# Reordering of the first weight splits on ScalarE and VectorE in the opening, and filler matmuls on TensorE between the first two modulation quarters

A Trainium2 kernel in raw Bass, reviewed for correctness before it was run.

## The reference

~~~python
import math
import jax, jax.numpy as jnp
from jax import lax
import numpy as np
D_MODEL = 1024
BATCH = 1
SEQ = 512
DEPTH = 2
GRID_W = 64
CTX_LEN = 256
N_EVEN = (DEPTH + 1) // 2
N_ODD = DEPTH // 2
EPS = 1e-6
NA_HEADS = 8
NA_HEAD_DIM = 64
D_A = NA_HEADS * NA_HEAD_DIM
NA_WIN_H_MAX = 8
NA_WIN_W = 16
D_B = 512
CONV_WIDTH = 31
D_IN_AB = 3 * D_A + 2 * D_B
ML_HEADS = 8
ML_QK_DIM = 64
ML_V_DIM = 128
D_CQK = ML_HEADS * ML_QK_DIM
D_CV = ML_HEADS * ML_V_DIM
ML_SHORT_CONV = 5
ML_CHUNK = 128
D_IN_C = 2 * D_CQK + 2 * D_CV + 4 * ML_HEADS
ROPE_BASE = 10000.0
D_FF = ((math.ceil(8 * D_MODEL / 3) + 255) // 256) * 256
kernel_name = 'hybrid_na_conformer_mlstm_dit_block'
def rms_norm(x, g):
    xf = x.astype(jnp.float32)
    y = xf * lax.rsqrt(jnp.mean(xf * xf, axis=-1, keepdims=True) + EPS)
    return (y * g.astype(jnp.float32)).astype(x.dtype)
def layer_norm(x, g, b):
    xf = x.astype(jnp.float32)
    mu = jnp.mean(xf, axis=-1, keepdims=True)
    var = jnp.mean(jnp.square(xf - mu), axis=-1, keepdims=True)
    y = (xf - mu) * lax.rsqrt(var + EPS)
    return (y * g.astype(jnp.float32) + b.astype(jnp.float32)).astype(x.dtype)
def modulate(x, g, shift, scale):
    return rms_norm(x, g) * (1 + scale) + shift
def depthwise_conv(x, w, b):
    width = w.shape[0]
    pad = width // 2
    y = lax.conv_general_dilated(x, w[:, None, :].astype(x.dtype), window_strides=(1,),
                                 padding=[(pad, width - 1 - pad)],
                                 dimension_numbers=('NWC', 'WIO', 'NWC'),
                                 feature_group_count=x.shape[-1])
    return y + b
def rope_1d(xa, pos):
    nf = xa.shape[-1] // 2
    inv = ROPE_BASE ** (-jnp.arange(nf, dtype=jnp.float32) / nf)
    ang = pos.astype(jnp.float32)[:, None] * inv[None, :]
    cos = jnp.cos(ang)[None, :, None, :]
    sin = jnp.sin(ang)[None, :, None, :]
    x1 = xa[..., :nf].astype(jnp.float32)
    x2 = xa[..., nf:].astype(jnp.float32)
    return jnp.concatenate([x1 * cos - x2 * sin, x1 * sin + x2 * cos], axis=-1).astype(xa.dtype)
def axial_rope(x, row_pos, col_pos):
    half = x.shape[-1] // 2
    return jnp.concatenate([rope_1d(x[..., :half], row_pos), rope_1d(x[..., half:], col_pos)], axis=-1)
def swiglu(h, w_gate, w_up, w_down):
    return (jax.nn.silu(h @ w_gate) * (h @ w_up)) @ w_down
def neighbourhood_attention(q, k, v, k_ctx, v_ctx, rpb):
    B, T, H, dh = q.shape
    rows = T // GRID_W
    win_h = min(NA_WIN_H_MAX, rows)
    n_loc = win_h * NA_WIN_W
    qg = q.reshape(B, rows, GRID_W, H, dh)
    kg = k.reshape(B, rows, GRID_W, H, dh)
    vg = v.reshape(B, rows, GRID_W, H, dh)
    col = jnp.arange(GRID_W)
    c0 = jnp.clip(col - NA_WIN_W // 2, 0, GRID_W - NA_WIN_W)
    col_idx = c0[:, None] + jnp.arange(NA_WIN_W)[None, :]
    col_rel = col_idx - col[:, None] + (NA_WIN_W - 1)
    rpb_cols = rpb[:, :, col_rel]
    def row_block(r):
        r0 = jnp.clip(r - win_h // 2, 0, rows - win_h)
        q_r = lax.dynamic_index_in_dim(qg, r, axis=1, keepdims=False)
        k_rows = lax.dynamic_slice_in_dim(kg, r0, win_h, axis=1)
        v_rows = lax.dynamic_slice_in_dim(vg, r0, win_h, axis=1)
        k_win = k_rows[:, :, col_idx]
        v_win = v_rows[:, :, col_idx]
        s_loc = jnp.einsum('bchd,bacwhd->bhcaw', q_r, k_win).astype(jnp.float32)
        row_rel = r0 + jnp.arange(win_h) - r + (NA_WIN_H_MAX - 1)
        bias = jnp.take(rpb_cols, row_rel, axis=1).transpose(0, 2, 1, 3)
        s_loc = (s_loc + bias[None].astype(jnp.float32)).reshape(B, H, GRID_W, n_loc)
        s_ctx = jnp.einsum('bchd,bnhd->bhcn', q_r, k_ctx).astype(jnp.float32)
        p = jax.nn.softmax(jnp.concatenate([s_loc, s_ctx], axis=-1), axis=-1).astype(v.dtype)
        p_loc = p[..., :n_loc].reshape(B, H, GRID_W, win_h, NA_WIN_W)
        p_ctx = p[..., n_loc:]
        return (jnp.einsum('bhcaw,bacwhd->bchd', p_loc, v_win)
                + jnp.einsum('bhcn,bnhd->bchd', p_ctx, v_ctx))
    o = lax.map(row_block, jnp.arange(rows))
    return o.transpose(1, 0, 2, 3, 4).reshape(B, T, H * dh)
def na_conv_mixer(h_lat, h_ctx, w_in, q_g, k_g, rpb, conv_w, conv_b, ln_g, ln_b, w_out, ctx_out):
    def project(h):
        B, T, _ = h.shape
        q, k, v, u, gt = jnp.split(h @ w_in, [D_A, 2 * D_A, 3 * D_A, 3 * D_A + D_B], axis=-1)
        heads = lambda a: a.reshape(B, T, NA_HEADS, NA_HEAD_DIM)
        q = rms_norm(heads(q), q_g) * NA_HEAD_DIM ** -0.5
        k = rms_norm(heads(k), k_g)
        return q, k, heads(v), u * jax.nn.sigmoid(gt)
    def conv_module(glu):
        y = depthwise_conv(glu, conv_w, conv_b)
        return jax.nn.silu(layer_norm(y, ln_g, ln_b))
    qc, kc, vc, glu_c = project(h_ctx)
    ql, kl, vl, glu_l = project(h_lat)
    att_lat = neighbourhood_attention(ql, kl, vl, kc, vc, rpb)
    out_lat = jnp.concatenate([att_lat, conv_module(glu_l)], axis=-1) @ w_out
    out_ctx = None
    if ctx_out:
        B, N = qc.shape[:2]
        s = jnp.einsum('bnhd,bmhd->bhnm', qc, kc).astype(jnp.float32)
        p = jax.nn.softmax(s, axis=-1).astype(vc.dtype)
        att_c = jnp.einsum('bhnm,bmhd->bnhd', p, vc).reshape(B, N, D_A)
        out_ctx = jnp.concatenate([att_c, conv_module(glu_c)], axis=-1) @ w_out
    return out_lat, out_ctx
def mlstm_chunkwise(q, k, v, ig, lf, state, return_h):
    B, H, T, dk = q.shape
    L = min(ML_CHUNK, T)
    nc = T // L
    def chunks(a):
        a = a.astype(jnp.float32).reshape(a.shape[:2] + (nc, L) + a.shape[3:])
        return jnp.moveaxis(a, 2, 0)
    causal = jnp.tril(jnp.ones((L, L), dtype=bool))
    def step(carry, xs):
        S, n, m = carry
        qc, kc, vc, igc, lfc = xs
        b = jnp.cumsum(lfc, axis=-1)
        b_end = b[..., -1]
        w_end = b_end[..., None] - b + igc
        m_new = jnp.maximum(b_end + m, jnp.max(w_end, axis=-1))
        decay = jnp.exp(b_end + m - m_new)
        wk = jnp.exp(w_end - m_new[..., None])
        S_new = decay[..., None, None] * S + jnp.einsum('bhl,bhlk,bhlv->bhkv', wk, kc, vc)
        n_new = decay[..., None] * n + jnp.einsum('bhl,bhlk->bhk', wk, kc)
        if not return_h:
            return (S_new, n_new, m_new), None
        g = b + m[..., None]
        dmat = jnp.where(causal, b[..., :, None] - b[..., None, :] + igc[..., None, :], -jnp.inf)
        m_q = jnp.maximum(g, jnp.max(dmat, axis=-1))
        p = jnp.exp(dmat - m_q[..., None]) * jnp.einsum('bhik,bhjk->bhij', qc, kc)
        inter = jnp.exp(g - m_q)
        num = inter[..., None] * jnp.einsum('bhik,bhkv->bhiv', qc, S) + jnp.einsum('bhij,bhjv->bhiv', p, vc)
        den = inter * jnp.einsum('bhik,bhk->bhi', qc, n) + jnp.sum(p, axis=-1)
        h = num / jnp.maximum(jnp.abs(den), jnp.exp(-m_q))[..., None]
        return (S_new, n_new, m_new), h
    carry, h = lax.scan(step, state, (chunks(q), chunks(k), chunks(v), chunks(ig), chunks(lf)))
    if return_h:
        h = jnp.moveaxis(h, 0, 2).reshape(B, H, T, -1)
    return h, carry
def mlstm_mixer(h_lat, h_ctx, w_in, conv_w, conv_b, gate_b, norm_g, w_out, row_pos, col_pos, ctx_out):
    def project(h, use_rope):
        B, T, _ = h.shape
        qk, v, o, gates = jnp.split(h @ w_in, [2 * D_CQK, 2 * D_CQK + D_CV, 2 * D_CQK + 2 * D_CV], axis=-1)
        qk = jax.nn.silu(depthwise_conv(qk, conv_w, conv_b))
        q, k = jnp.split(qk, 2, axis=-1)
        q = q.reshape(B, T, ML_HEADS, ML_QK_DIM) * ML_QK_DIM ** -0.5
        k = k.reshape(B, T, ML_HEADS, ML_QK_DIM)
        if use_rope:
            q = axial_rope(q, row_pos, col_pos)
            k = axial_rope(k, row_pos, col_pos)
        v = v.reshape(B, T, ML_HEADS, ML_V_DIM)
        heads = lambda a: jnp.transpose(a, (0, 2, 1, 3))
        g = jnp.transpose(gates.astype(jnp.float32) + gate_b.astype(jnp.float32), (0, 2, 1))
        ig_f, ig_b, fg_f, fg_b = jnp.split(g, 4, axis=1)
        return (heads(q), heads(k), heads(v), o, ig_f, ig_b,
                jax.nn.log_sigmoid(fg_f), jax.nn.log_sigmoid(fg_b))
    rev = lambda a: jnp.flip(a, axis=2)
    qc, kc, vc, oc, igf_c, igb_c, lff_c, lfb_c = project(h_ctx, False)
    ql, kl, vl, ol, igf_l, igb_l, lff_l, lfb_l = project(h_lat, True)
    B, H = ql.shape[:2]
    zero = (jnp.zeros((B, H, ML_QK_DIM, ML_V_DIM), jnp.float32),
            jnp.zeros((B, H, ML_QK_DIM), jnp.float32),
            jnp.zeros((B, H), jnp.float32))
    hcf, st_f = mlstm_chunkwise(qc, kc, vc, igf_c, lff_c, zero, ctx_out)
    hcb, st_b = mlstm_chunkwise(rev(qc), rev(kc), rev(vc), rev(igb_c), rev(lfb_c), zero, ctx_out)
    hlf, _ = mlstm_chunkwise(ql, kl, vl, igf_l, lff_l, st_f, True)
    hlb, _ = mlstm_chunkwise(rev(ql), rev(kl), rev(vl), rev(igb_l), rev(lfb_l), st_b, True)
    def finish(h, o):
        Bh, Hh, T, dv = h.shape
        h = rms_norm(jnp.transpose(h, (0, 2, 1, 3)), norm_g.reshape(Hh, dv)).reshape(Bh, T, Hh * dv)
        return (h.astype(o.dtype) * jax.nn.sigmoid(o)) @ w_out
    out_lat = finish(hlf + rev(hlb), ol)
    out_ctx = finish(hcf + rev(hcb), oc) if ctx_out else None
    return out_lat, out_ctx
def setup_inputs(seed: int = 0) -> dict:
    key = jax.random.key(seed)
    ks = iter(jax.random.split(key, 40))
    nrm = lambda shape, s: jax.random.normal(next(ks), shape, jnp.float32) * s
    D = D_MODEL
    inp = {}
    inp['x'] = nrm((BATCH, SEQ, D), 1.0)
    inp['c'] = nrm((BATCH, D), 1.0)
    inp['ctx'] = nrm((BATCH, CTX_LEN, D), 1.0)
    inp['c_ctx'] = nrm((D,), 1.0)
    inp['ada_w'] = nrm((DEPTH, D, 6 * D), 0.5 * D ** -0.5)
    inp['ada_b'] = nrm((DEPTH, 6 * D), 0.02)
    inp['norm_mix_g'] = 1.0 + nrm((DEPTH, D), 0.02)
    inp['norm_ffn_g'] = 1.0 + nrm((DEPTH, D), 0.02)
    inp['ffn_w_gate'] = nrm((DEPTH, D, D_FF), D ** -0.5)
    inp['ffn_w_up'] = nrm((DEPTH, D, D_FF), D ** -0.5)
    inp['ffn_w_down'] = nrm((DEPTH, D_FF, D), D_FF ** -0.5)
    inp['ab_w_in'] = nrm((N_EVEN, D, D_IN_AB), D ** -0.5)
    inp['na_q_norm_g'] = 1.0 + nrm((N_EVEN, NA_HEAD_DIM), 0.02)
    inp['na_k_norm_g'] = 1.0 + nrm((N_EVEN, NA_HEAD_DIM), 0.02)
    inp['na_rpb'] = nrm((N_EVEN, NA_HEADS, 2 * NA_WIN_H_MAX - 1, 2 * NA_WIN_W - 1), 0.1)
    inp['conv_w'] = nrm((N_EVEN, CONV_WIDTH, D_B), CONV_WIDTH ** -0.5)
    inp['conv_b'] = nrm((N_EVEN, D_B), 0.02)
    inp['conv_ln_g'] = 1.0 + nrm((N_EVEN, D_B), 0.02)
    inp['conv_ln_b'] = nrm((N_EVEN, D_B), 0.02)
    inp['ab_w_out'] = nrm((N_EVEN, D_A + D_B, D), (D_A + D_B) ** -0.5)
    inp['ml_w_in'] = nrm((N_ODD, D, D_IN_C), D ** -0.5)
    inp['ml_conv_w'] = nrm((N_ODD, ML_SHORT_CONV, 2 * D_CQK), ML_SHORT_CONV ** -0.5)
    inp['ml_conv_b'] = nrm((N_ODD, 2 * D_CQK), 0.02)
    inp['ml_gate_b'] = jnp.concatenate([nrm((N_ODD, 2 * ML_HEADS), 0.1),
                                        3.0 + nrm((N_ODD, 2 * ML_HEADS), 0.5)], axis=-1)
    inp['ml_norm_g'] = 1.0 + nrm((N_ODD, D_CV), 0.02)
    inp['ml_w_out'] = nrm((N_ODD, D_CV, D), D_CV ** -0.5)
    return inp
def reference(x, c, ctx, c_ctx, ada_w, ada_b, norm_mix_g, norm_ffn_g, ffn_w_gate, ffn_w_up, ffn_w_down,
              ab_w_in, na_q_norm_g, na_k_norm_g, na_rpb, conv_w, conv_b, conv_ln_g, conv_ln_b, ab_w_out,
              ml_w_in, ml_conv_w, ml_conv_b, ml_gate_b, ml_norm_g, ml_w_out):
    T = x.shape[1]
    t = jnp.arange(T)
    row_pos = t // GRID_W
    col_pos = t % GRID_W
    s_lat = jax.nn.silu(c)
    s_ctx = jax.nn.silu(c_ctx)
    for l in range(DEPTH):
        last = l == DEPTH - 1
        j = l // 2
        mod_lat = (s_lat @ ada_w[l] + ada_b[l])[:, None, :]
        mod_ctx = s_ctx @ ada_w[l] + ada_b[l]
        sh1, sc1, g1, sh2, sc2, g2 = jnp.split(mod_lat, 6, axis=-1)
        csh1, csc1, cg1, csh2, csc2, cg2 = jnp.split(mod_ctx, 6, axis=-1)
        h_lat = modulate(x, norm_mix_g[l], sh1, sc1)
        h_ctx = modulate(ctx, norm_mix_g[l], csh1, csc1)
        if l % 2 == 0:
            out_lat, out_ctx = na_conv_mixer(h_lat, h_ctx, ab_w_in[j], na_q_norm_g[j], na_k_norm_g[j], na_rpb[j],
                                             conv_w[j], conv_b[j], conv_ln_g[j], conv_ln_b[j], ab_w_out[j],
                                             not last)
        else:
            out_lat, out_ctx = mlstm_mixer(h_lat, h_ctx, ml_w_in[j], ml_conv_w[j], ml_conv_b[j], ml_gate_b[j],
                                           ml_norm_g[j], ml_w_out[j], row_pos, col_pos, not last)
        x = x + g1 * out_lat
        x = x + g2 * swiglu(modulate(x, norm_ffn_g[l], sh2, sc2), ffn_w_gate[l], ffn_w_up[l], ffn_w_down[l])
        if not last:
            ctx = ctx + cg1 * out_ctx
            ctx = ctx + cg2 * swiglu(modulate(ctx, norm_ffn_g[l], csh2, csc2),
                                     ffn_w_gate[l], ffn_w_up[l], ffn_w_down[l])
    return x
_drawn_inputs = setup_inputs
def setup_inputs(seed=0):
    import zlib
    import numpy as np
    out = dict(_drawn_inputs(seed))
    spreads = {}
    factors = {'norm_mix_g': 8.0,
     'norm_ffn_g': 6.523,
     'na_q_norm_g': 8.0,
     'na_k_norm_g': 8.0,
     'na_rpb': 8.0,
     'conv_b': 8.0,
     'conv_ln_g': 24.254,
     'conv_ln_b': 25.829,
     'ml_conv_b': 64.0,
     'ml_norm_g': 64.0}
    for name, (base, spread) in spreads.items():
        noise = np.random.default_rng([zlib.crc32(name.encode()), seed]).standard_normal(out[name].shape)
        drawn = base * np.exp(spread * noise) if base else spread * noise
        out[name] = __import__('jax').numpy.asarray(drawn.astype(out[name].dtype))
    for name, factor in factors.items():
        out[name] = (out[name] * factor).astype(out[name].dtype)
    return out
~~~

## The kernel before

This version passed the check below.

Parts that the change does not touch are left out, as marked.

~~~python
import concourse.bass as bass
from concourse import mybir
from contextlib import ExitStack
import numpy as np
D = 1024
KT = D // 128
LAT, CTX = 512, 256
T = LAT + CTX
F = 2816
FT = F // 128
GD_END = 24
GROUPS = ((0, 6), (6, 6), (12, 6), (18, 4))
PLAIN = 2
PAIRS = tuple(f0 + nf - PLAIN for f0, nf in GROUPS)
FIRST = (0,) + PAIRS[:-1]
GRID = 64
ROWS = LAT // GRID
WIN = 16
TAPS = 31
MTAPS = 5
EPS = 1e-6
BIG = 1e30
CH = LAT // 128
NC = T // 128
R_V = 0
R_AB = R_V + 4
R_O0 = R_AB + 16
R_F0 = R_O0 + 8
R_ML = R_F0 + 2 * PLAIN + 32
R_GATE = R_ML + 16
R_O1 = R_GATE + 8
R_F1 = R_O1 + 8
NP = R_F1 + 2 * PLAIN + 32
NB = FT - PLAIN
NR = NP + 4 * NB
# ... lines 36 to 46 left out
BLOCK_AT = block_stream()
SPLIT_AT = {1: 1, 5: 2, 6: 3, 3: 4, 2: 5, 7: 6, 4: 7}
SM = {}
# ... lines 50 to 55 left out
NSM = _at
CN = {}
# ... lines 58 to 62 left out
NCN = _at
LOG_EXP = "natural_log_exp_and_others"
KB_OFF = (0, 64, 192, 320, 448)
VSLOT = {1: 0, 2: 1, 3: 2, 5: 3, 6: 4, 0: 5, 4: 6}
VPIECES = ((1, 64, 128), (2, 192, 128), (3, 320, 128), (5, 512, 128), (6, 640, 128), (0, 0, 64), (4, 448, 64))
# ... lines 68 to 74 left out
AB = tuple((x[0], int(x[1])) for x in "g0 u0 g1 u1 V0 q0 k0 g2 u2 V1 q1 k1 g3 u3 q2 k2 V2 q3 k3 V3".split())
AB_P = {x: p for p, x in enumerate(AB)}
AB_ROWS = tuple(R_V + hp if kind == "V" else R_AB + 4 * hp + "qkug".index(kind) for kind, hp in AB)
PRE = 10
NU = 24
SLOT_K = ((0, 3), (3, 6), (6, 8))
ADA_R = 8
LATE = {17: 0, 19: 1, 20: 2, 21: 3}
EARLY_K = {22: (0, 1), 23: (2,)}
TAIL = 17
# ... lines 85 to 92 left out
ORDER = ((4, 5, 0, 1, 2, 3), (5, 4, 3, 2, 1, 0))
STEP = ((2, 3, 4, 5), (5, 4, 3, 2))
NML = 24
WOVEN = 6
# ... lines 97 to 108 left out
def program(nc, A, out):
    f32, f32r = mybir.dt.float32, mybir.dt.float32r
    ACT, ALU, AX = mybir.ActivationFunctionType, mybir.AluOpType, mybir.AxisListType
    ctx = ExitStack()
    with ctx:
        def sb(name, shape, dt=f32):
            return ctx.enter_context(nc.sbuf_tensor(name, shape, dt))
        def sem(name):
            return ctx.enter_context(nc.semaphore(name))
        X = sb("X", [128, KT, T])
        with nc.sbuf_tensor("h_early", [128, 2, KT * T], f32) as h_early:
            pass
        h_hi, h_lo = sb("h_hi", [128, KT, T], f32r), sb("h_lo", [128, KT, T], f32r)
        with nc.sbuf_tensor("c_early", [128, 2, KT * T], f32) as c_early:
# ... lines 123 to 125 left out
        with nc.sbuf_tensor("w_early", [128, 2, 2048], f32) as w_early:
# ... lines 127 to 137 left out
        NSCR = 11200
        HALF = T // 2
        SUM_AT = 8 * HALF + 1408
        with nc.sbuf_tensor("scr", [128, NSCR], f32) as scr:
# ... lines 142 to 147 left out
        PS = ctx.enter_context(nc.psum_tensor("PS", [128, 8, 512], f32))
        PSf = PS[:, :, :].rearrange("p b n -> p (b n)")
        G = [PSf[:, 0:1024], PSf[:, 1024:2048]]
        x_spill = nc.dram_tensor("x_spill", (128, KT, LAT), f32, kind="Internal").ap()
# ... lines 152 to 186 left out
        GAP_R = {1: 0, 2: 8, 3: 10}
        GAP_W = {1: [adaw[:, 0], adaw[:, 1]] + [scr[:, 1536 + 1024 * i:2560 + 1024 * i] for i in range(6)],
                 2: [adaw[:, 0], adaw[:, 1]] + [scr[:, b:b + 1024] for b in (2048, 3072, 4096, 5120, 6912, 7936)],
                 3: [adaw[:, 0]] + [scr[:, 1536 + 1024 * i:2560 + 1024 * i] for i in range(7)]}
        GAP_ROWS = {1: 7680, 2: 8960, 3: 8704}
        GAP_BANK = {1: (4, 5), 2: (1, 0), 3: (4, 5)}
# ... lines 193 to 196 left out
        SUMS = [[tw[:, x, y] for y in range(2)] for x in range(2)] + [[h_hi[:, 0:4, HALF:T], h_lo[:, 0:4, HALF:T]]]
        SUMS += [[v[:, 6:8].rearrange("p a (b n) -> p (a b) n", b=2) for v in (c_hi, c_lo)]]
        SUM_RAW = (four(tw_raw[:, 0, 1]), four(tw_raw[:, 1, 1]), b12, four(c_early[:, 1, 6 * T:8 * T]))
        B11, B21, B22 = ([x[:, a:a + 4, b:b + HALF] for x in (h_hi, h_lo)] for a, b in ((0, 0), (4, 0), (4, HALF)))
        MOVING = (B11, SUMS[2], SUMS[1], B21, SUMS[0], SUMS[3], B22)
        LH = LAT // 2
# ... lines 203 to 210 left out
        SLOTS = [[x[:, j, a:a + 4] for x in (w_hi, w_lo)] for j in range(2) for a in (0, 4)]
        SLOTS += [[slot4[:, 0], slot4[:, 1]]]
        BLOCK_SLOT = (0, 1, 2, 3, 4, 2, 3)
        BLOCK_BANK = (0, 1, 2, 3, 5, 6, 7)
# ... lines 215 to 240 left out
        SPAN = LAT + CTX + 30
# ... lines 242 to 267 left out
        BX = (0, 448, 960)
# ... lines 269 to 274 left out
        LATE_W = ([late[:, i] for i in range(4)], [adaw[:, 0], adaw[:, 1], late2[:, 0], late2[:, 1]])
# ... lines 276 to 385 left out
        NORM_T = (T, T, T, LAT)
# ... lines 387 to 390 left out
        H_AT, R_AT = (0, 8, 24, 40), (0, 1, 3, 5)
# ... lines 392 to 414 left out
        def _(sp):
# ... lines 416 to 418 left out
            for i in range(4):
                for c in range(2):
                    src = A["ada"][8 * c + 2 * i:8 * c + 2 * i + 2].rearrange("a p n -> p a n")
                    sp.dma_start(ada_w0[i][:, 2 * c:2 * c + 2], src).then_inc(s_ada0[i], 16)
                if i == 0:
                    sp.dma_start(const[:, 0:128], A["const"][:, 0:128]).then_inc(s_ident, 16)
# ... lines 425 to 452 left out
            R = R_F0 + 2 * PLAIN
# ... lines 454 to 479 left out
            R = R_F1 + 2 * PLAIN
# ... lines 481 to 505 left out
        def _(pool):
# ... lines 507 to 578 left out
            for n in range(16):
                hp, h, d = unit_of(n)
                H = 2 * hp + h
# ... lines 582 to 592 left out
            nc.gpsimd.tensor_tensor(SUM_RAW_1[2], e22, e12, ALU.subtract).then_inc(s_tsp, 1)
        def split_hi(act, half, j, first=False, tiles=KT):
            act.wait_ge(s_raw[j], 16 * half + 16)
            if not first:
                act.wait_ge(s_gemm, 2 * half + (j - 1))
            nc.scalar.activation(w_hi[:, j, 0:tiles], raw[:, j].rearrange("p (k n) -> p k n", k=KT)[:, 0:tiles],
                                 ACT.Copy).then_inc(s_hi, 1)
        def split_lo(dve, half, j, tiles=KT):
            dve.wait_ge(s_hi, 2 * half + (j + 1))
            nc.vector.tensor_tensor(w_lo[:, j, 0:tiles], raw[:, j].rearrange("p (k n) -> p k n", k=KT)[:, 0:tiles],
# ... lines 603 to 647 left out
        BOTH = ((0, LAT), (LAT, T))
        ONLY = ((0, LAT),)
        SSA = PSf[:, 2048:2048 + T]
        SSB = PSf[:, 3072:3072 + T]
        SSR = PSf[:, 1024:1024 + T]
# ... lines 653 to 660 left out
        OT = [PS[:, 6 if U < TAIL or U == NU - 1 else 2 + U % 2, 0:128] for U in range(NU)]
        ADP = [PSf[:, (4 + n % 2) * 512 + 8 * n:(4 + n % 2) * 512 + 8 * n + 8] for n in range(4)]
        ADM, ADL = PS[:, 7, 0:4], PS[:, 1, 384:392]
        ADQ = PSf[:, 5 * 512:5 * 512 + 8]
# ... lines 665 to 668 left out
        LAY_COLS = (BOTH, ONLY)
# ... lines 670 to 675 left out
        SSN = (SSA, SSB, SSB, SSB)
# ... lines 677 to 679 left out
        HT = [PS[:, 2 + o % 4, :] for o in range(8)]
        ALLG = PS[:, 6, 0:192].rearrange("p (x a h) -> p x a h", x=2 * NC, a=2)
        SH1, SC1, G1, SH2, SC2, G2 = (8 * i for i in range(6))
        NORM_SH = (SH1, SH2, 48 + SH1, 48 + SH2)
        NORM_SC = (SC1, SC2, 48 + SC1, 48 + SC2)
        XUP = {1: R_O0 + 8, 2: R_ML, 3: R_O1 + 8}
# ... lines 686 to 706 left out
        def _(act):
# ... lines 708 to 768 left out
            def ffn_first():
# ... lines 770 to 796 left out
                def ada_copy(r):
                    act.wait_ge(s_adm, 52 + 4 * r)
                    nc.scalar.activation(adr_f[:, 0:128], PS[:, 4, 0:128], ACT.Copy).then_inc(s_adr, 1)
                split_hi(act, half, 0)
                act.wait_ge(s_nwh, 16)
                gate_silu(half - 1)
                act.wait_ge(s_gf[1], half)
                hidden_hi(0)
                split_hi(act, half, 1)
                sum_hi(0)
                gate_silu(half)
# ... lines 808 to 813 left out
                for g, (f0, nf) in enumerate(GROUPS):
# ... lines 815 to 835 left out
                    act.wait_ge(s_bp, 7 * q + 2)
                    split_hi(act, R // 2, 0, tiles=nf)
                    act.wait_ge(s_bl, 7 * q + 7)
                    act.wait_ge(s_bp, 7 * q + 5)
# ... lines 840 to 846 left out
                    for o in range(8):
# ... lines 848 to 852 left out
                        if o < 7 or g == 3:
                            split_hi(act, (R + o + 1) // 2, (R + o + 1) % 2, tiles=nf if o < 7 else KT)
                        else:
                            block_hi(act, q + 1, 0)
# ... lines 857 to 861 left out
                        if g == 3:
                            x_updated(2, o)
                            if o == 7:
                                split_hi(act, (R + 9) // 2, 1)
                    R += 8
            def ffn():
# ... lines 868 to 898 left out
                def pair_hi(q, at):
                    act.wait_ge(s_f, 2 * q + 2)
                    hidden_hi(at)
                split_hi(act, half, 0)
                act.wait_ge(s_nwh, 24)
                gate_silu(half - 1)
                act.wait_ge(s_gf[1], half)
                hidden_hi(0)
                split_hi(act, half, 1)
                sum_hi(0)
                stream_hi(act, NB, 1)
# ... lines 910 to 915 left out
                for g, (f0, nf) in enumerate(GROUPS):
                    first, end = NB + FIRST[g], NB + PAIRS[g]
                    tile = PLAIN - f0 - NB
                    for q in range(first, end):
                        last = q + 1 == end
                        if q == first:
                            copied_1(q)
                        stream_hi(act, q, 3)
                        stream_hi(act, q, 2)
                        if q > first:
                            copied_1(q)
                        stream_hi(act, q, 7)
# ... lines 928 to 932 left out
                        if q == NB:
                            sum_hi(3)
                        if q > first:
                            pair_hi(q - 1, q - 1 + tile)
                        if not last:
                            stream_hi(act, q + 1, 1)
                        else:
                            act.wait_ge(s_bp, BLOCK_AT[q, 5])
                            split_hi(act, R // 2, 0, tiles=nf)
                        copied_u2(q)
                        if not last:
# ... lines 944 to 948 left out
                    act.wait_ge(s_bp, BLOCK_AT[q, 2])
                    split_hi(act, R // 2, 1, tiles=nf)
                    pair_hi(q, q + tile)
                    with act.Fori(1, 4) as i:
                        half = act.snap(i + R // 2)
                        split_hi(act, half, 0, tiles=nf)
                        split_hi(act, half, 1, tiles=nf)
                    if g < 3:
                        for b in (1, 5, 6):
                            stream_hi(act, q + 1, b)
                    R += 8
            def out_proj(layer):
                R = R_O0 if layer == 0 else R_O1
                w = 1 + 2 * layer
                nc.scalar.preload_act_table_set(LOG_EXP)
                for o in range(8):
                    if o:
                        split_hi(act, (R + o + 1) // 2, (R + o + 1) % 2)
                    x_updated(w, o)
                split_hi(act, (R + 9) // 2, 1)
                if layer == 0:
                    pieces_hi(1, 16)
                else:
                    norm_rstd(3)
                    act.wait_ge(s_mod, 26)
                    for k in range(KT):
                        norm_hi(3, k)
                        nc.scalar.activation(h_whole[k // 4][:, k % 4, 0:LAT], norm_u(3, k)[:, 0:LAT], ACT.Identity,
                                             bias=mod[:, NORM_SH[3] + k, 0:1]).then_inc(s_nwh, 1)
                        if k in (1, 2):
                            gap_copy(3, k - 1)
                nc.scalar.preload_act_table(ACT.Silu)
            act.wait_ge(s_small, 16)
            act.wait_ge(s_sz, 1)
            nc.scalar.activation(sT[:, :, 0:2], sm("c", 0, 16).rearrange("p (k s) -> p k s", s=2), ACT.Silu).then_inc(s_sT, 1)
            nc.scalar.preload_act_table_set(LOG_EXP)
            act.wait_ge(s_eps, 1)
            for k in range(KT - 1):
                act.wait_ge(s_xp[k // 2], 16)
                nc.scalar.activation(sq0[k], X[:, k], ACT.Square).then_inc(s_nsq, 1 if k < 6 else 2)
            norm_rstd(0)
            split_hi(act, 0, 0, first=True)
            for n in range(4):
                act.wait_ge(s_adm, 4 * n + 4)
                if n >= 2:
                    act.wait_ge(s_ads, n - 1)
                nc.scalar.activation(adr_0[:, n % 2], PS[:, 6 + n % 2, 0:128], ACT.Copy).then_inc(s_adr, 1)
                if n == 1:
                    split_hi(act, 0, 1, first=True)
                act.wait_ge(s_mod, n + 1)
                norm_hi(0, 2 * n)
                norm_hi(0, 2 * n + 1)
            def split_next(p):
                split_hi(act, p // 2, p % 2)
            def v_out(i):
                p = AB_P["V", i]
                evicting(act, p)
                if i:
                    act.wait_ge(s_vX, i)
                g = ab_dst(p)
                gr = g[:, 0:LAT].rearrange("p (a c) -> p a c", a=ROWS)
                nc.scalar.activation(vT[:, 0:64].rearrange("p (a c) -> p a c", a=8), gr[:, :, 0:8], ACT.Copy)
                for b in range(3):
                    nc.scalar.activation(vT[:, 64 + 128 * b:192 + 128 * b].rearrange("p (a c) -> p a c", a=8),
                                         gr[:, :, 8 + 16 * b:24 + 16 * b], ACT.Copy)
                nc.scalar.activation(vT[:, 448:512].rearrange("p (a c) -> p a c", a=8), gr[:, :, 56:64], ACT.Copy)
                nc.scalar.activation(vT[:, LAT:T], g[:, LAT:T], ACT.Copy).then_inc(s_gf[p % 2], 1)
            def q_out(p, hp):
                g, qB = ab_dst(p), qBs[:, hp % 2]
                evicting(act, p)
                if hp >= 2:
                    act.wait_ge(s_S, 6 * hp - 6)
                nc.scalar.activation(qB[:, 0:LAT].rearrange("p (c a) -> p a c", a=ROWS),
                                     g[:, 0:LAT].rearrange("p (a c) -> p a c", a=ROWS), ACT.Copy)
                nc.scalar.activation(qB[:, LAT:T], g[:, LAT:T], ACT.Copy).then_inc(s_gf[p % 2], 1)
            def k_out(p, hp):
                g, kB = ab_dst(p), kBs[:, hp % 2]
                gr = g[:, 0:LAT].rearrange("p (a c) -> p a c", a=ROWS)
                evicting(act, p)
# ... lines 1028 to 1040 left out
            def qk_rstd(m):
                act.wait_ge(s_ss, m + 1)
                nc.scalar.activation(sq, SSA if m < 2 else SSR, ACT.Ln, scale=1.0 / 64, bias=eps[:]).then_inc(s_ln, 1)
                act.wait_ge(s_ln, m + 1)
                nc.scalar.activation(sq, sq, ACT.Exp, scale=-0.5).then_inc(s_rs, 1)
# ... lines 1046 to 1184 left out
            def ml_split(i):
                split_hi(act, (R_ML + i) // 2, i % 2)
            def ml_out(i):
                act.wait_ge(s_gemm, R_ML + i + 1)
# ... lines 1189 to 1218 left out
            def exponentials2(n):
                hp, h, d = unit_of(n)
                H = 2 * hp + h
# ... lines 1222 to 1340 left out
        def _(dve):
            V = nc.vector
# ... lines 1343 to 1411 left out
            def gain(w, g):
                V.scalar_tensor_tensor(out=amod[:, w], in0=mod[:, NORM_SC[w]:NORM_SC[w] + 8], scalar=1.0,
                                       in1=g[:, :, None].to_broadcast([128, 8, 2]), op0=ALU.add, op1=ALU.mult)\
                    .then_inc(s_amod, 1)
            def residual(half, j, o, gate, segs, first=None):
                dve.wait_ge(s_gemm, 2 * half + (j + 1))
                dve.wait_ge(s_gf[j], half)
                for s, a, b in segs:
# ... lines 1420 to 1424 left out
                    elif first:
                        i.then_inc(first, 1)
            def ffn_first():
                R, half, segs = R_F0, R_F0 // 2 + 1, norm_cols(1)
# ... lines 1429 to 1507 left out
                dve.wait_ge(s_nwh, 16)
                split_lo(dve, half, 0)
                gated(half - 1)
                h_sum(SUM_RAW[0], b12, b11)
                hidden_lo(0, 0)
                split_lo(dve, half, 1)
                dve.wait_ge(s_ts, 1)
                h_sum(SUM_RAW[2], b22, b12)
# ... lines 1516 to 1527 left out
                for g, (f0, nf) in enumerate(GROUPS):
                    for q in range(FIRST[g], PAIRS[g]):
# ... lines 1530 to 1557 left out
                        else:
                            split_lo(dve, R // 2, 0, tiles=nf)
                        up0(q)
                        gated0(q)
# ... lines 1562 to 1566 left out
                    for o in range(8):
                        if o < 7 or g == 3:
                            split_lo(dve, (R + o + 1) // 2, (R + o + 1) % 2, tiles=nf if o < 7 else KT)
                        if g == 3 and o == 7:
                            residual((R + o) // 2, 1, o, G2, pieces(2), s_x7)
# ... lines 1572 to 1579 left out
                        if g == 3:
# ... lines 1581 to 1587 left out
                            if o == 7:
                                split_lo(dve, (R + 9) // 2, 1)
                        if g < 3 and o in (2, 5):
                            ada_mods(2 + 2 * g + o // 3)
# ... lines 1592 to 1594 left out
            def ffn():
# ... lines 1596 to 1654 left out
                dve.wait_ge(s_nwh, 24)
                split_lo(dve, half, 0)
                gated(half - 1)
                h_sum(SUM_RAW_1[0], e12, e11)
                hidden_lo(0, 0)
                split_lo(dve, half, 1)
                dve.wait_ge(s_ts, 5)
                h_sum(SUM_RAW_1[1], e22, SUM_RAW_1[0])
# ... lines 1663 to 1672 left out
                for g, (f0, nf) in enumerate(GROUPS):
                    first, end = NB + FIRST[g], NB + PAIRS[g]
                    tile = PLAIN - NB
                    for q in range(first, end):
                        last = q + 1 == end
                        if q > first:
                            up_1(q - 1)
                        weight_sum(q, 3)
                        stream_lo(dve, q, 6)
                        if q > first:
                            gated_1(q - 1)
                        stream_lo(dve, q, 3)
# ... lines 1685 to 1690 left out
                        stream_lo(dve, q, 7)
                        if q > first:
                            gated_0(q - 1)
                        stream_lo(dve, q, 4)
                        if q == NB:
                            sum_lo(3)
                        if q > first:
                            hidden_lo(q - 1 + tile, q - 1 + tile - f0)
                        if not last:
                            weight_sum(q + 1, 1)
                            stream_lo(dve, q + 1, 1)
                        else:
                            split_lo(dve, R // 2, 0, tiles=nf)
                        gate_1(q)
                        if not last:
# ... lines 1706 to 1709 left out
                    gated_1(q)
                    split_lo(dve, R // 2, 1, tiles=nf)
                    gated_0(q)
                    hidden_lo(q + tile, q + tile - f0)
                    with dve.Fori(0, 3) as i:
                        half_r = dve.snap(i + R // 2)
                        o = dve.snap(2 * i)
                        residual(half_r, 0, o, 48 + G2, ((0, 0, LAT),))
                        split_lo(dve, half_r + 1, 0, tiles=nf)
                        residual(half_r, 1, o + 1, 48 + G2, ((0, 0, LAT),))
                        split_lo(dve, half_r + 1, 1, tiles=nf)
                    half_e = R // 2 + 3
                    residual(half_e, 0, 6, 48 + G2, ((0, 0, LAT),))
                    if g < 3:
                        stream_lo(dve, q + 1, 1)
                        for i in range(3):
                            weight_sum(q + 1, i)
                        stream_lo(dve, q + 1, 5)
                    residual(half_e, 1, 7, 48 + G2, ((0, 0, LAT),))
                    R += 8
            def out_proj(layer, segs):
                R = R_O0 if layer == 0 else R_O1
                w = 1 + 2 * layer
                for o in range(8):
                    if o:
                        split_lo(dve, (R + o + 1) // 2, (R + o + 1) % 2)
                    if o == 7 and layer == 0:
                        residual((R + o) // 2, 1, o, G1, pieces(1), s_x7)
                    else:
                        residual((R + o) // 2, o % 2, o, 48 * layer + G1, segs)
                    if 0 < o < 7:
                        norm_add(w, o)
                split_lo(dve, (R + 9) // 2, 1)
            V.memset(sT[:], 0.0).then_inc(s_sz, 1)
            V.memset(eps[:], EPS).then_inc(s_eps, 1)
            V.memset(ones_0, 1.0).then_inc(s_eps, 1)
            dve.wait_ge(s_small, 16)
            V.tensor_scalar(qg8[:], sm("q_g", 0), 0.125, None, ALU.mult).then_inc(s_q8, 1)
            for p in range(3):
                dve.wait_ge(s_nsq, 2 * p + 2)
                V.tensor_tensor(sq0[2 * p], sq0[2 * p], sq0[2 * p + 1], ALU.add).then_inc(s_nacc, 1 if p < 2 else 2)
            dve.wait_ge(s_xp[3], 16)
            V.tensor_tensor(sq0[7], X[:, 7], X[:, 7], ALU.mult).then_inc(s_nacc, 2)
            split_lo(dve, 0, 0)
            pairs = mod[:, 0:16].rearrange("p (c k) s -> p c k s", c=2)
            bias = small[:, SM["ada_b"][0]:SM["ada_b"][0] + 16].rearrange("p (c k) -> p c k", c=2)
            for n in range(4):
                ks2 = slice(2 * n, 2 * n + 2)
                dve.wait_ge(s_ads, n + 1)
                V.tensor_tensor(pairs[:, :, ks2], ADP[n].rearrange("p (c k s) -> p c k s", c=2, k=2),
                                bias[:, :, ks2, None].to_broadcast([128, 2, 2, 2]), ALU.add).then_inc(s_mod, 1)
                dve.wait_ge(s_mod, n + 1)
                V.scalar_tensor_tensor(out=amod[:, 0, ks2], in0=mod[:, SC1 + 2 * n:SC1 + 2 * n + 2], scalar=1.0,
                                       in1=sm("mix_g", 2 * n, 2)[:, :, None].to_broadcast([128, 2, 2]),
                                       op0=ALU.add, op1=ALU.mult).then_inc(s_amod, 1)
                if n == 0:
                    dve.wait_ge(s_nss, 1)
                    dve.wait_ge(s_nrs, 1)
                if n == 1:
                    split_lo(dve, 0, 1)
                dve.wait_ge(s_amod, n + 1)
                norm_scaled(0, 2 * n)
                norm_scaled(0, 2 * n + 1)
                norm_lo(0, 2 * n)
                norm_lo(0, 2 * n + 1)
            def split_rest(p):
                split_lo(dve, p // 2, p % 2)
            def v_in(i):
                at = v_base(i)
                dve.wait_ge(s_vX, i + 1)
                V.tensor_copy(Vt[:, 0:5, 128 * i:128 * i + 128],
                              PSf[:, at:at + 640].rearrange("p (b f) -> p b f", b=5)).then_inc(s_v, 1)
                V.tensor_copy(Vt[0:64, 5:7, 128 * i:128 * i + 128],
                              PSf[0:64, at + 640:at + 896].rearrange("p (b f) -> p b f", b=2)).then_inc(s_v, 1)
            cs = [0]
            def conv_steps(n):
                for _ in range(n):
                    i, j = cs[0] // TAPS, cs[0] % TAPS
                    y, src, w = convy[i], glus[i % 2][:, j:j + SPAN], sm("conv_w", TAPS * i + j)
                    if j:
                        dve.wait_ge(s_conv, cs[0])
                        V.scalar_tensor_tensor(out=y, in0=src, scalar=w, in1=y, op0=ALU.mult, op1=ALU.add)\
                            .then_inc(s_conv, 1)
                    else:
                        evicted(dve, AB_P["u", i])
                        V.tensor_scalar(y, src, w, sm("conv_b", i), ALU.mult, ALU.add).then_inc(s_conv, 1)
                    cs[0] += 1
            def glu_out(p, i):
                g, dst = ab_dst(p), glus[i % 2]
                evicting(dve, p)
                dve.wait_ge(s_sg, i + 1)
                if i >= 2:
                    assert cs[0] >= TAPS * (i - 1)
                    dve.wait_ge(s_conv, TAPS * (i - 1))
                V.tensor_tensor(dst[:, 15:15 + LAT], g[:, 0:LAT], sgm[:, 0:LAT], ALU.mult)
                V.tensor_tensor(dst[:, 557:557 + CTX], g[:, LAT:T], sgm[:, LAT:T], ALU.mult).then_inc(s_gf[p % 2], 1)
# ... lines 1806 to 1809 left out
            def biased_max(U):
# ... lines 1811 to 1823 left out
                else:
                    V.tensor_reduce(out=tmp(1, U), in_=PS[:, 4:6, 0:nk], axis=AX.X, op=ALU.max, negate=True)\
                        .then_inc(s_neg, 1)
            def normalise(U):
# ... lines 1828 to 1882 left out
            TAPS_AT = 5 * (5,) + (3,) + 5 * (6,) + 4 * (5,)
# ... lines 1884 to 1956 left out
            def ml_split(i):
                split_lo(dve, (R_ML + i) // 2, i % 2)
            def short_conv(hp, x, j0=0, j1=MTAPS):
                pad, y, n = ((qpad, qs, LAT), (kpad, ks, LAT + 4 + CTX))[x]
# ... lines 1961 to 1993 left out
            def states(hp, d):
# ... lines 1995 to 1997 left out
                S = Sst[hp % 2]
# ... lines 1999 to 2024 left out
            def finish(n):
                hp, h, d = unit_of(n)
                H = 2 * hp + h
# ... lines 2028 to 2172 left out
        def _(pe):
            MM = nc.tensor.matmul
            def norm_sum(w):
                pe.wait_ge(s_nacc, 6 * w + 6)
                if w in (1, 2):
                    for p, (_, a, b) in enumerate(pieces(w)):
                        MM(sum_view(w, p), ones, nacc[:, a:b], start=True, stop=False)
                    for p, (_, a, b) in enumerate(pieces(w)):
                        if p == 0:
                            pe.wait_ge(s_nsp, w)
                        else:
                            pe.wait_ge(s_nsq, 8 * w + 8)
                        MM(sum_view(w, p), ones, ring[:, 1, a:b], start=False, stop=True).then_inc(s_nss, 1)
                    return
                for _, a, b in norm_cols(w):
                    MM(SSN[w][:, a:b], ones, nacc[:, a:b], start=True, stop=False)
                pe.wait_ge(s_nsq, 8 * w + 8)
                for _, a, b in norm_cols(w):
                    last = MM(SSN[w][:, a:b], ones, norm_ring(w)[:, 1, a:b], start=False, stop=True)
                last.then_inc(s_nss, 1)
            def first_pair(w, half, cols, k0=0, k1=KT):
# ... lines 2194 to 2232 left out
            def ada_two_turned():
                MM(ADM, adr_m, fold2[:], start=True, stop=True).then_inc(s_ads, 1)
            def ada_four(ws, bank, at=0):
                for k in range(KT):
# ... lines 2237 to 2240 left out
            def ada_turned(adr, dst):
                pick = ident.rearrange("p (g r) -> p g r", g=4)[:, :, 0:2]
                MM(dst.rearrange("p (g s) -> p g s", g=4), adr, pick, start=True, stop=True).then_inc(s_ads, 1)
            def ada_gap(w):
                r = GAP_R[w]
# ... lines 2246 to 2273 left out
            def ffn_first():
                R = R_F0
# ... lines 2276 to 2334 left out
            def ffn():
                R = R_F1
# ... lines 2337 to 2342 left out
                for g, (f0, nf) in enumerate(GROUPS):
                    first, end = NB + FIRST[g], NB + PAIRS[g]
                    for q in range(first, end):
                        stream_block(q, 1)
                        stream_block(q, 5)
                        if q > first:
                            stream_block(q - 1, 4)
                        for b in (6, 3, 2, 7):
# ... lines 2351 to 2414 left out
            def out_proj(layer):
                R = R_O0 if layer == 0 else R_O1
                if layer == 0:
                    cat_pair()
                else:
                    gate_pair()
                with pe.Fori(1, 4) as i:
                    half = pe.snap(i + R // 2)
                    for j in range(2):
                        product(pe, half, j, c_hi, c_lo, LAY_COLS[layer])
            def first_quarter(n, *js):
                for j in js:
                    for low in range(2):
                        pe.wait_ge((s_hi, s_lo)[low], j + 1)
                        for k in (2 * n, 2 * n + 1):
                            pe.wait_ge(s_h, k + 1)
                            for x, m in (((w_lo, h_hi),) if low else ((w_hi, h_hi), (w_hi, h_lo))):
                                for a, b in BOTH:
                                    last = MM(G[j][:, a:b], x[:, j, k], m[:, k, a:b], start=(k == 0 and m is h_hi and not low),
                                              stop=(k == KT - 1 and low == 1))
                    if n == 3:
                        last.then_inc(s_gemm, 1)
            pe.wait_ge(s_eps, 2)
            for k in (0, 2, 4, 6, 7):
                if k == 6:
                    pe.wait_ge(s_nsq, 8)
                else:
                    pe.wait_ge(s_nacc, {0: 1, 2: 2, 4: 4, 7: 6}[k])
                for a, b in BOTH:
                    last = MM(SSA[:, a:b], ones_0, sq0[k][:, a:b], start=(k == 0), stop=(k == KT - 1))
            last.then_inc(s_nss, 1)
            pe.wait_ge(s_sT, 1)
            for n in range(4):
                pe.wait_ge(s_ada0[n], 32)
                if n >= 2:
                    pe.wait_ge(s_adr, n - 1)
                ada_four([ada_w0[n][:, q] for q in range(4)], 6 + n % 2)
                if n == 0:
                    pe.wait_ge(s_ident, 16)
                    pe.wait_ge(s_nln, 1)
                if n >= 2:
                    pe.wait_ge(s_mod, n - 1)
                if n == 1:
                    first_quarter(0, 0)
                pe.wait_ge(s_adr, n + 1)
                ada_turned(adr_0[:, n % 2], ADP[n])
                if n == 1:
                    first_quarter(0, 1)
                elif n:
                    first_quarter(n - 1, 0, 1)
            first_quarter(3, 0, 1)
            pe.wait_ge(s_const, 16)
            def ab_product(p, k0=0, k1=KT):
                dst = ab_dst(p)
                if k0 == 0:
                    pe.wait_ge(s_hi, p + 1)
                    if p >= 3:
                        evicted(pe, p - 3 if p < PRE else p - 1)
                for low in range(2):
                    if low and k0 == 0:
                        pe.wait_ge(s_lo, p + 1)
                    for k in range(k0, k1):
                        for n, (w, m) in enumerate(((w_lo, h_hi),) if low else ((w_hi, h_hi), (w_hi, h_lo))):
                            for a, b in BOTH:
                                last = MM(dst[:, a:b], w[:, p % 2, k], m[:, k, a:b],
                                          start=(k == 0 and n == 0 and not low), stop=(k == KT - 1 and low == 1))
                if k1 == KT:
                    last.then_inc(s_gemm, 1)
            def qk_sum(m):
                pe.wait_ge(s_sq, m + 1)
                for a, b in BOTH:
                    last = MM((SSA if m < 2 else SSR)[:, a:b], cn("pair"), sq[:, a:b], start=True, stop=True)
                last.then_inc(s_ss, 1)
            def scores(U):
# ... lines 2489 to 2498 left out
                for h, hr in enumerate(heads):
                    last = MM(PS[:, 4 + h, 0:CTX], q[hr, 128 * t:128 * t + 128], k[hr, LAT:T], start=True, stop=True)
                if t < 4:
                    k0, k1 = KB_OFF[t], (KB_OFF + (LAT,))[t + 2]
                    for h, hr in enumerate(heads):
                        last = MM(PS[:, 4 + h, 256:256 + k1 - k0], q[hr, 128 * t:128 * t + 128], k[hr, k0:k1],
                                  start=True, stop=True)
                last.then_inc(s_S, 1)
            def transpose_probs(U):
# ... lines 2508 to 2638 left out
            def gates_spread():
                pe.wait_ge(s_g3, 1)
                for c in range(NC):
                    for d in range(2):
                        at = 96 * d + 16 * gate_at(d, c)
                        pick = fold4[0:64].rearrange("p (a d h) -> p d a h", a=2, d=2)[:, d]
                        last = MM(PS[:, 6, at:at + 16].rearrange("p (a h) -> p a h", a=2), gT[0:64, 128 * c:128 * c + 128],
                                  pick, start=True, stop=True)
                last.then_inc(s_g1, 1)
            pe.wait_ge(s_wgl, 1)
# ... lines 2649 to 2685 left out
            def rotate(hp):
# ... lines 2687 to 2691 left out
                for x, y in enumerate((qs, ks)):
                    MM(PS[:, 2 + x], cn("rot"), y[:, 0:LAT], start=True, stop=True).then_inc(s_rot, 1)
            def transpose_values(hp, h):
                ml_evicted(pe, 4 * hp + 2 + h)
# ... lines 2696 to 2716 left out
            def updates(hp, d):
# ... lines 2718 to 2721 left out
                for i in range(NC - 1):
                    c = ORDER[d][i]
                    for h in range(2):
                        last = MM(PS[64 * h:64 * h + 64, 2 + i // 3, 129 * (i % 3):129 * (i % 3) + 129],
                                  kw[:, d, c, 64 * h:64 * h + 64], vaug[hp % 2][:, h, c], start=True, stop=True)
                last.then_inc(s_su, 1)
            def key_query(H):
# ... lines 2729 to 2733 left out
                for c in range(CH):
                    cc = slice(128 * c, 128 * c + 128)
                    last = MM(PS[:, 4, cc], qkr[hr, hp % 2, 1, cc], qkr[hr, hp % 2, 0, cc], start=True, stop=True)
                last.then_inc(s_kq, 1)
            def maxima(n):
                pe.wait_ge(s_rs2, n + 1)
                if n:
                    pe.wait_ge(s_ib, 4 * n)
                MM(PS[:, 5].rearrange("p (a i) -> p a i", a=2), ones_r, rs_r, start=True, stop=True).then_inc(s_R, 1)
            def outputs(n):
                hp, h, d = unit_of(n)
# ... lines 2745 to 2769 left out
            MM(PS[:, 7, 48:96], cn("from"), lff[:, 48:96], start=True, stop=True)
            MM(PS[:, 7, 96:192], ones, lff, start=True, stop=True).then_inc(s_g1, 1)
            ml_product(2, 0, 2)
            pe.wait_ge(s_g2, 5)
            MM(PS[0:48, 4, 0:128], ga[:, 0:48], ident, start=True, stop=True)
            MM(PS[0:48, 4, 128:256], ga[:, 48:96], ident, start=True, stop=True).then_inc(s_g1, 1)
            ml_product(2, 2, 5)
            pe.wait_ge(s_g2, 8)
# ... lines 2778 to 2837 left out
def _chunks(w, tiles):
    K, N = w.shape
# ... lines 2840 to 2900 left out
def kernel(**inputs):
# ... lines 2902 to 2905 left out
    for name, v in _layout(inputs).items():
        a = np.ascontiguousarray(v)
        arrays[f"in_{name}"] = a
        A[name] = nc.dram_tensor(f"in_{name}", a.shape, mybir.dt.from_np(a.dtype), kind="ExternalInput").ap()
    out = nc.dram_tensor("out_x", (128, KT, LAT), mybir.dt.float32, kind="ExternalOutput").ap()
# ... lines 2911 to 2915 left out
~~~

## The change

The opening of layer 0 is bound by the chain from the modulation matmuls through the first norm to the first projection. The change lets ScalarE copy the modulation row before it splits the first weight tile, and lets VectorE produce the first normalised tiles before its own low split. TensorE would otherwise sit idle waiting for the second modulation weights, so it runs twelve matmuls into the norm-sum region, whose sum has already been consumed, to keep its clock up.

~~~diff
--- before.py
+++ after.py
@@ -986,16 +986,15 @@
             for k in range(KT - 1):
                 act.wait_ge(s_xp[k // 2], 16)
                 nc.scalar.activation(sq0[k], X[:, k], ACT.Square).then_inc(s_nsq, 1 if k < 6 else 2)
             norm_rstd(0)
-            split_hi(act, 0, 0, first=True)
             for n in range(4):
                 act.wait_ge(s_adm, 4 * n + 4)
                 if n >= 2:
                     act.wait_ge(s_ads, n - 1)
                 nc.scalar.activation(adr_0[:, n % 2], PS[:, 6 + n % 2, 0:128], ACT.Copy).then_inc(s_adr, 1)
-                if n == 1:
-                    split_hi(act, 0, 1, first=True)
+                if n < 2:
+                    split_hi(act, 0, n, first=True)
                 act.wait_ge(s_mod, n + 1)
                 norm_hi(0, 2 * n)
                 norm_hi(0, 2 * n + 1)
             def split_next(p):
@@ -1749,9 +1748,8 @@
                 dve.wait_ge(s_nsq, 2 * p + 2)
                 V.tensor_tensor(sq0[2 * p], sq0[2 * p], sq0[2 * p + 1], ALU.add).then_inc(s_nacc, 1 if p < 2 else 2)
             dve.wait_ge(s_xp[3], 16)
             V.tensor_tensor(sq0[7], X[:, 7], X[:, 7], ALU.mult).then_inc(s_nacc, 2)
-            split_lo(dve, 0, 0)
             pairs = mod[:, 0:16].rearrange("p (c k) s -> p c k s", c=2)
             bias = small[:, SM["ada_b"][0]:SM["ada_b"][0] + 16].rearrange("p (c k) -> p c k", c=2)
             for n in range(4):
                 ks2 = slice(2 * n, 2 * n + 2)
@@ -1764,15 +1762,17 @@
                                        op0=ALU.add, op1=ALU.mult).then_inc(s_amod, 1)
                 if n == 0:
                     dve.wait_ge(s_nss, 1)
                     dve.wait_ge(s_nrs, 1)
-                if n == 1:
-                    split_lo(dve, 0, 1)
                 dve.wait_ge(s_amod, n + 1)
                 norm_scaled(0, 2 * n)
                 norm_scaled(0, 2 * n + 1)
+                if n == 1:
+                    split_lo(dve, 0, 1)
                 norm_lo(0, 2 * n)
                 norm_lo(0, 2 * n + 1)
+                if n == 0:
+                    split_lo(dve, 0, 0)
             def split_rest(p):
                 split_lo(dve, p // 2, p % 2)
             def v_in(i):
                 at = v_base(i)
@@ -2444,11 +2444,16 @@
                     last = MM(SSA[:, a:b], ones_0, sq0[k][:, a:b], start=(k == 0), stop=(k == KT - 1))
             last.then_inc(s_nss, 1)
             pe.wait_ge(s_sT, 1)
             for n in range(4):
-                pe.wait_ge(s_ada0[n], 32)
+                if n != 1:
+                    pe.wait_ge(s_ada0[n], 32)
                 if n >= 2:
                     pe.wait_ge(s_adr, n - 1)
+                if n == 1:
+                    for _ in range(12):
+                        MM(SSA[:, 0:LAT], ones_0, sq0[0][:, 0:LAT], start=True, stop=True)
+                    pe.wait_ge(s_ada0[n], 32)
                 ada_four([ada_w0[n][:, q] for q in range(4)], 6 + n % 2)
                 if n == 0:
                     pe.wait_ge(s_ident, 16)
                     pe.wait_ge(s_nln, 1)
~~~

## The check

The check is the build for the chip, then a run in the instruction-level simulator with its race detector on. The run must end, and the outputs must be finite and agree with the reference within bounds. The ways it can end:

A. it passes
B. a data race: two accesses to the same memory (SBUF, PSUM or DRAM) that nothing orders, a PSUM bank conflict among them
C. a semaphore race: a wait that different increments can meet, or an increment or clear that is not ordered with a wait and can change what the wait sees
D. deadlock or hang: instructions wait on each other for ever, whether the build finds the cycle, the simulator stops, or the run times out
E. NaN or inf turns up in an output or on the way
F. wrong values: finite, but they differ from the reference by more than the check allows
G. a read of memory that was never written or still holds another tile's data, or an access out of bounds
H. the build refuses the kernel: no space, an operand or instruction that the hardware rules do not allow, or a check of the builder such as low-precision accumulation
I. the chip stops the program with an error

## The review, before the run

**PSUM written by the filler matmuls (most risk).** The new code at n == 1 issues twelve `MM(SSA[:, 0:LAT], ones_0, sq0[0][:, 0:LAT], start=True, stop=True)`. `SSA = PSf[:, 2048:2048 + T]` and LAT = 512, so the target is `PSf` columns 2048 to 2559, all of bank 4 on all partitions.

The old norm sum there is finished with. At n == 0 the tensor queue passes `pe.wait_ge(s_nln, 1)`, so the logarithm that reads `SSA` should be done.

Bank 4 has a second user. `ADP[n]` starts at `(4 + n % 2) * 512 + 8 * n`, so `ADP[0]` is columns 2048 to 2055, the first eight columns of the filler's output. At the end of trip n == 0, `ada_turned(adr_0[:, 0], ADP[0])` writes it and increments `s_ads`. VectorE waits `s_ads >= 1` and then reads it in `V.tensor_tensor(pairs[:, :, ks2], ADP[n]..., ...).then_inc(s_mod, 1)`.

The next question is what holds the fillers until that read ends:
- `if n != 1: pe.wait_ge(s_ada0[n], 32)` is skipped on this trip.
- `if n >= 2: pe.wait_ge(s_adr, n - 1)` is not taken.
- `pe.wait_ge(s_ada0[1], 32)` comes after the fillers, and is only a DMA wait anyway.
- The guard for this reuse, `if n >= 2: pe.wait_ge(s_mod, n - 1)`, first runs at n == 2, where `ADP[2]` returns to bank 4.

So no wait lies between the matmul that writes `ADP[0]` and the first filler. The fillers follow directly in TensorE's queue, while VectorE still has to see `s_ads` and start its read. TensorE's write and VectorE's read of the same eight columns are unordered.

Even on disjoint columns this would be a conflict. The Trainium skill's PSUM page says a TensorE write and a VectorE access to one bank and quadrant at the same time raise a collision. The old code avoided that: at n == 1 it wrote banks 7, 0, 1 and 5 only.

If the fillers win, `ADP[0]` holds column sums of squares instead of the shift and scale for k = 0 and 1. The first two modulated tiles are then wrong, so wrong values are the second consequence. The race detector should stop on the pair first.

**`sq0[0]` and `ones_0` as filler operands.** Both are written before the real norm sum reads them: `s_eps >= 2`, and `s_nacc >= 1` for k == 0. Later writers of `sq0[0]`'s storage cannot all be seen, so aliasing with the norm ring stays open. It could only add another race.

**ScalarE order.** `split_hi(act, 0, n, first=True)` for n = 0 and 1 still gives `s_hi` 1 and then 2. It waits only on `s_raw`. The adr copy needs `s_adm` from `ada_four`, which needs nothing from the splits. Safe.

**VectorE order.** `split_lo` for tile 0 still precedes that for tile 1, so `s_lo` is 1 and then 2. Tile 0 waits `s_hi >= 1`, which ScalarE issues before it waits on `s_mod`. Tile 1 waits `s_hi >= 2`, which follows from `s_adm >= 8` with no need of VectorE. At n == 1 the split comes after `norm_scaled`, so ScalarE's `norm_hi` has its input. No cycle found.

**TensorE's use of the splits.** `first_quarter(0, 0)` at n == 1 waits `s_hi`, then `s_h`, then `s_lo >= 1`. VectorE reaches that split at the end of trip 0, without waiting on `first_quarter`. Safe.

**Counts.** The fillers carry no increment, so `s_nss`, `s_ads`, `s_adm` and `s_gemm` are unchanged. The `s_ada0[1]` wait has moved but still precedes `ada_four`.

**Build rules.** A 512-column fp32 output in one bank, with operands already paired in the norm sum, is legal.

**Numerics.** The splits compute the same values in a different order.

The place that deserves the least trust is the filler's output on bank 4 beside `ADP[0]`. A wait on `s_mod >= 1` ahead of the fillers, or a target in a bank nobody is using, would close it.

Chances: A 5%, B 87%, C 1%, D 1%, E 1%, F 4%, G 1%, H 0%, I 0%.

Forecast: B.

## The result

The version failed with a data race.

~~~text
PsumBankConflict: PSUM bank conflict (core 0): DVE READ(PS) and the earlier PE WRITE(PS) both use PSUM bank 4, partitions 0-31, and nothing orders them: the earlier instruction is PE instruction #52 and engine DVE is only synchronized with PE instructions through #43. Two engines may not access one 2048-byte PSUM bank within the same 32-partition quadrant at the same time, reads included and whether or not their bytes overlap (here partitions 0-127 on PE and 0-127 on DVE): the bank is one single-ported RAM per partition and the hardware does not arbitrate. On trn2 the NEFF runs to completion and NRT reports TRAINIUM_NC_ERROR_TYPE_PSUM_COLLISION (NRT_EXEC_COMPLETED_WITH_ERR, code 1004), a colliding read can return corrupted data and a colliding Activation or DVE write is mostly dropped; measured for every pairing of a PE write, an Activation read or write and a DVE read or write in one block, clean across quadrants and across banks. Order the two with a semaphore wait, or put them on different banks. (neuron-cc's scheduler fences such pairs, in a pass concourse does not run; Tile serializes the accesses to each PSUM bank.)
Prior Instruction I-8325 :  PE Matmult out=[dt.float32@PS_set+2048:[[4096, 128], [1, 512]]] in=[dt.float32@adaw_set:[[2048, 128], [1, 512]], dt.float32@scr_set+8448:[[11200, 128], [1, 128]]] start_tensor_calc=True stop_tensor_calc=True tile_size=(128, 128) tile_position=(0, 0) 
Current Instruction I-3849 : DVE TensorTensor wait:S[ada_sums_done]>=1 out=[dt.float32@mod_set:[[192, 128], [16, 2], [1, 4]]] in=[dt.float32@PS_set+2048:[[4096, 128], [1, 8]], dt.float32@small_set:[[338, 128], [8, 2], [1, 2], [0, 2]]] op=AluOpType.add  update:S[mod_ready]++1
~~~

## The repair

A later version passed the same check. Against the failing version:

~~~diff
--- before.py
+++ after.py
@@ -2445,19 +2445,19 @@
             last.then_inc(s_nss, 1)
             pe.wait_ge(s_sT, 1)
             for n in range(4):
                 if n != 1:
                     pe.wait_ge(s_ada0[n], 32)
                 if n >= 2:
                     pe.wait_ge(s_adr, n - 1)
                 if n == 1:
                     for _ in range(12):
-                        MM(SSA[:, 0:LAT], ones_0, sq0[0][:, 0:LAT], start=True, stop=True)
+                        MM(PS[:, 5, 0:LAT], ones_0, sq0[4][:, 0:LAT], start=True, stop=True)
                     pe.wait_ge(s_ada0[n], 32)
                 ada_four([ada_w0[n][:, q] for q in range(4)], 6 + n % 2)
                 if n == 0:
                     pe.wait_ge(s_ident, 16)
                     pe.wait_ge(s_nln, 1)
                 if n >= 2:
                     pe.wait_ge(s_mod, n - 1)
                 if n == 1:
                     first_quarter(0, 0)
~~~

## Why

**The fault.** The lines at fault are the fillers in trip n == 1 of TensorE's modulation loop:

`MM(SSA[:, 0:LAT], ones_0, sq0[0][:, 0:LAT], start=True, stop=True)`

`SSA` starts at `PSf` column 2048 and LAT is 512, so each filler writes columns 2048 to 2559. That is the whole of bank 4 on 128 partitions. `ADP[0]` starts at (4 + 0) * 512 + 0 = 2048 and is eight columns wide, so it lies inside the filler's output.

**The order of events.**
1. In trip n == 0, TensorE runs `ada_turned(adr_0[:, n % 2], ADP[n])`, which writes `ADP[0]` and increments `s_ads`.
2. VectorE, in its own trip n == 0, passes `dve.wait_ge(s_ads, n + 1)` and reads `ADP[0]` in the add that increments `s_mod`.
3. TensorE does not wait for that read. In trip n == 1, `if n != 1:` skips the `s_ada0` wait and `if n >= 2:` skips the `s_adr` wait, so the fillers come straight after step 1. The wait on `s_ada0[1]` stands after them and concerns a DMA only.

The existing guard, `if n >= 2: pe.wait_ge(s_mod, n - 1)`, covers the old reuse of bank 4 by `ADP[2]`. The fillers use the bank one trip before that guard runs.

**How the message fits.** The current instruction is the VectorE add that waits for `ada_sums_done` >= 1 and reads eight columns at PS+2048. The prior one is a TensorE matmul of 512 columns at PS+2048, with start and stop both set, which is the filler's form.

VectorE was synchronized with TensorE through #43, and the write was #52. The norm sum is ten matmuls. If `ada_four` issues 32, `ada_turned` is #43 and the fillers are #44 to #55, so #52 is the ninth. Part of `ada_four` is left out, so this count is an inference.

**What the repair does.** It changes one line, and its new destination `PS[:, 5, 0:LAT]` removes the conflict. Bank 5 covers columns 2560 to 3071, and its neighbours in time are ordered:
- The tail of `SSA` (2560 to 2815) is followed by `pe.wait_ge(s_nln, 1)` in trip n == 0. By its name this marks the end of the logarithm that reads the sum; that code is left out.
- `ADP[1]` (2568 to 2575) is written later in trip n == 1 by the same engine, after the fillers. VectorE reads it only at `s_ads` >= 2.
- `ADP[3]` is written after `s_mod` >= 2.

So nothing in the code shown has another engine using bank 5 while the fillers run. This is a cure and does not merely silence the check.

**What has nothing to do with it.** The moved `split_hi` and `split_lo` calls and the moved `s_ada0[1]` wait are unchanged in the version that passed. The operand change from `sq0[0]` to `sq0[4]` cannot affect a conflict over PSUM.

**What stays open.** The failing run stopped at the first conflict, so it does not show whether `sq0[0]` would have met a later writer and needed replacing. Keeping bank 4 and waiting for `s_mod` >= 1 before the fillers should also order the pair; that was not run. No run shows whether any filler result reached `mod`.

## On a chip

It can, if the two accesses overlap in time. The Trainium skill's PSUM page reports that a TensorE write and a VectorE read on one bank and quadrant at the same time raise a collision, that the run completes with status 1004, and that the read mostly returns wrong data. Even without simultaneous access, the code lets a filler replace `ADP[0]` with sums of squares before VectorE reads it, which would spoil the shift and scale of the first two tiles; no run here was on a chip.

## The review in hindsight

The forecast and its reason were right. The deciding step was to turn both names into columns, `SSA` at 2048 to 2559 and `ADP[0]` at 2048 to 2055, and then to walk the waits of trip n == 1 and find that the `s_mod` guard starts only at n == 2. The tool reported that same pair of accesses.

One sentence is incomplete: "at n == 1 it wrote banks 7, 0, 1 and 5 only". In that trip `first_quarter(0, 1)` also writes `G[1]`, which is `PSf[:, 1024:2048]`, banks 2 and 3. Bank 4 is still absent from the list, so the conclusion stands.

Another is wrong in a detail: it says that `s_hi >= 2` needs nothing from VectorE. ScalarE passes `act.wait_ge(s_mod, n + 1)` in trip n == 0 before it reaches the second `split_hi`, and VectorE increments `s_mod`. That increment comes from VectorE's own trip n == 0, before its wait for tile 1, so this adds no cycle.

The review left the reuse of `sq0[0]` open. The repair replaced that operand, but no run shows whether it had to.

## What to carry to other kernels

When filler work is given a scratch destination, convert it to bank numbers and list every tensor that shares those banks, because another small result may already live where a finished sum used to be. A wait that shows the old contents were consumed says nothing about a newer tenant of the same bank. When work is inserted into an earlier loop trip, check whether the guard for that bank is conditional on a later trip, as `if n >= 2` was here.
